# A change to a kernel

A Trainium2 kernel in raw Bass. Each change is traced through the code before it is run; then its result is given, and at the end why.

## The inputs

From the reference program:

~~~python
D_MODEL = 1024
BATCH = 1
SEQ = 256
DEPTH = 1
DEC_BATCH = 8
DEC_SEQ = 1
PAST_LEN = 2048
PAGE_SIZE = 128
N_MEM = 256
CHUNK = 128
A_GROUPS = 4
A_GROUP_DIM = 128
A_WIDTH = A_GROUPS * A_GROUP_DIM
B_PAIRS = ((128, 1), (512, 4), (2048, 16))
B_HEADS_PER_GROUP = 4
B_HEADS = B_HEADS_PER_GROUP * len(B_PAIRS)
B_HEAD_DIM = 64
B_WIDTH = B_HEADS * B_HEAD_DIM
B_OUT = B_HEADS_PER_GROUP * B_HEAD_DIM
BAND_BLOCK = 128
C_HEADS = 4
C_HEAD_DIM = 128
C_WIDTH = C_HEADS * C_HEAD_DIM
N_BRANCH = 3
REL_BUCKETS = 32
REL_MAX_DIST = 2048
N_EXPERTS = 32
TOP_K = 4
D_FF = D_MODEL
SWIGLU_LIMIT = 7.0
SWIGLU_ALPHA = 1.702
MOE_BLOCK = 128
EPS = 1e-6
NEG_INF = -1e30
IN_SPLITS = (B_WIDTH, 2 * B_WIDTH, 3 * B_WIDTH, 3 * B_WIDTH + A_WIDTH, 3 * B_WIDTH + 2 * A_WIDTH, 3 * B_WIDTH + 2 * A_WIDTH + C_WIDTH)
IN_WIDTH = 3 * B_WIDTH + 2 * A_WIDTH + C_WIDTH + N_BRANCH * D_MODEL
kernel_name = 'hybrid_gmlp_dilated_moe_step'
~~~

The reference program's inputs, by name, type and shape:

~~~text
x_prompt: float32 [1, 256, 1024]
x_sample: float32 [8, 1, 1024]
cache_win0_kv: float32 [1, 8, 128, 2, 4, 64]
cache_win1_kv: float32 [1, 8, 512, 2, 4, 64]
cache_win2_kv: float32 [1, 8, 2048, 2, 4, 64]
cache_mem_kv: float32 [1, 8, 256, 2, 4, 128]
mem_prompt: float32 [1, 256, 1024]
rel_bias: float32 [32, 12]
norm_mix: float32 [1, 1024]
norm_mem: float32 [1, 1024]
w_in: float32 [1, 1024, 6912]
ln_v_g: float32 [1, 512]
ln_v_b: float32 [1, 512]
w_spatial: float32 [1, 4, 128, 128]
b_spatial: float32 [1, 4, 128]
w_mem_kv: float32 [1, 1024, 1024]
w_branch_a: float32 [1, 512, 1024]
w_branch_b: float32 [1, 256, 1024]
w_branch_c: float32 [1, 512, 1024]
w_out: float32 [1, 1024, 1024]
norm_ffn: float32 [1, 1024]
w_router: float32 [1, 1024, 32]
b_router: float32 [1, 32]
w_gate_up: float32 [1, 32, 1024, 2048]
b_gate_up: float32 [1, 32, 2048]
w_down: float32 [1, 32, 1024, 1024]
b_down: float32 [1, 32, 1024]
norm_final: float32 [1024]
~~~

## The kernel

This version passes the check below. Parts that the changes do not touch are left out, as marked.

~~~python
import math
from contextlib import ExitStack
import concourse.bass as bass
import numpy as np
from concourse import mybir
F32 = mybir.dt.float32
BF16 = mybir.dt.bfloat16
I32 = mybir.dt.int32
U32 = mybir.dt.uint32
ALU = mybir.AluOpType
ACT = mybir.ActivationFunctionType
AX = mybir.AxisListType
P = 128
D = 1024
KD = D // P
SEQ = 256
NS = 8
NT = SEQ + NS
TILES = ((0, 128), (128, 128), (256, NS))
PAIRS = ((128, 1), (512, 4), (2048, 16))
NG = len(PAIRS)
HPG = 4
NH = NG * HPG
HD = 64
BW = NH * HD
REL_BUCKETS = 32
REL_MAX_DIST = 2048
AG = 4
NM = 256
CH = 4
CD = 128
E = 32
TOPK = 4
EPS = 1e-6
NEG = -1e30
LIMIT = 7.0
ALPHA = 1.702
C_SCALE = 1.0 / math.sqrt(CD)
B_SCALE = 1.0 / math.sqrt(HD)
SLOTS = 64
PASSES = -(-NT // SLOTS)
CHUNKS = KD + KD // 2
ROUND = 2
HALF = NS // 2
VALUE_ROUNDS = {7: 0, 11: 1, 15: 2, 17: 3}
USED = CHUNKS - 2
PAIRED = KD // 2
PARTS = 3
HANK = 384
QO, KO, VO, UO, ZO, CO, GO = 0, BW, 2 * BW, 3 * BW, 3 * BW + 512, 3 * BW + 1024, 3 * BW + 1536
def t5_bucket(dist):
    dist = np.maximum(np.asarray(dist), 0)
    exact = REL_BUCKETS // 2
    ratio = np.log(np.maximum(dist, exact) / exact) / math.log(REL_MAX_DIST / exact)
    large = np.minimum(exact + (ratio * (REL_BUCKETS - exact)).astype(np.int32), REL_BUCKETS - 1)
    return np.where(dist < exact, dist, large).astype(np.int32)
# ... lines 57 to 79 left out
    def cols(w, a, b):
        return w[0, :, a:b].rearrange("(k p) c -> p k c", p=P)
    def whole(w, p):
        return w[0].rearrange("(k p) c -> p k c", p=p)
# ... lines 84 to 92 left out
def schedule():
    s = [("vec",)] + [("memT", k) for k in range(KD)] + [("xn",)] + [("kc", h) for h in range(CH)] + [("xT", k) for k in range(KD)]
    s += [("vc", t) for t in range(2)] + [("kct", t) for t in range(2)]
    s += [("q", m) for m in range(6)] + [("rel", g) for g in range(NG)] + [("sbias",), ("wsp",)] + [("k", m) for m in range(6)]
    s += [("v", t, 0) for t in range(3)] + [("v", t, 1) for t in range(3)]
    s += [("kt", t, n) for t in range(3) for n in range(2)] + [("qc", m) for m in range(4)]
    big = [("zv", t) for t in range(3)] + [("zu", m) for m in range(4)]
    s += [("qs", 0), ("qs", 1), ("qcs",), big[0], ("qrest",), ("vts",), ("qlow",), ("selfb",)]
    big = big[1:]
    for b in range(NS):
        if b == 3:
            s += [("norm_v",)]
        s += [("sk", b), ("skc", b)]
        if b < len(big):
            s += [big[b]]
    s += [("vat",), ("sp", 0), ("sp", 1), ("sp", 2), ("sp", 3), ("slog",)]
    units = [("C", h, t) for t in range(2) for h in range(CH)] + [("B", h, t) for t in range(2) for h in range(HPG)]
    for n in range(len(units) + 2):
        if n < len(units):
            s += [("score", n, units[n])]
        if n < 16:
            s += [("p" if n % 2 == 0 else "g", "a", n // 2)]
        if 1 <= n <= len(units):
            s += [("turn", n - 1, units[n - 1])]
        if n >= 2:
            s += [("mix", n - 2, units[n - 2])]
        if n == 2:
            s += [("stop",)]
# ... lines 121 to 131 left out
            s += [("p", br, m), ("g", br, m)]
    s += [("wos", 0), ("wos", 1), ("wo", 0, 0), ("woz", 0), ("wo", 0, 1), ("woz", 1), ("scale", 0), ("hi", 2), ("hi", 0)]
    s += [("wo", 1, 0), ("xt", 2, 0), ("xt", 0, 0), ("rest", 2), ("wo", 1, 1), ("xt", 0, 1), ("xt", 1, 0), ("scale", 1), ("xt", 1, 1)]
    s += [("rest", 0), ("hi", 1), ("lo", 2), ("rt",), ("rest", 1), ("lg",), ("top",), ("lo", 0), ("lo", 1), ("pos",)]
    return s
ROTATING = {"vec", "wsp", "rel", "sbias", "memT", "kc", "xT", "vc", "kct", "q", "k", "v", "kt", "qc", "qs", "qcs", "vts",
            "selfb", "skc", "zv", "zu", "vat", "sp", "p", "g", "ssum", "svb", "svc", "svbt", "svct", "wos", "wo", "woz", "xt", "rt", "lg", "pos"}
LAST_USE = {("kc", 3): 0, ("vc", 1): 1, ("q", 3): 2, ("k", 1): 3, ("k", 5): 4, ("v", 2, 0): 5, ("v", 2, 1): 6, ("qc", 3): 7,
            ("zv", 2): 8, ("zu", 3): 9}
for _n, _br in enumerate("acb"):
    LAST_USE[("g", _br, 3)] = 10 + 3 * _n
    LAST_USE[("p", _br, 7)] = 11 + 3 * _n
    LAST_USE[("g", _br, 7)] = 12 + 3 * _n
LAST_USE[("wo", 1, 0)] = 19
LAST_USE[("wo", 1, 1)] = 20
NORMED = {2: 0, 0: 1, 1: 2}
ROWS_DONE = {("wo", 0, 0): 1, ("woz", 0): 2, ("wo", 0, 1): 3, ("woz", 1): 4, ("wo", 1, 0): 5, ("wo", 1, 1): 6}
def build(nc, I, C, O):
# ... lines 150 to 155 left out
    with ExitStack() as ctx:
        def sb(name, shape, dt=F32):
            return ctx.enter_context(nc.sbuf_tensor(name, shape, dt))
        def sem(name):
            return ctx.enter_context(nc.semaphore(name))
        weights_at = sb("weights", [P, CHUNKS * 2048])
        scratch = weights_at[:, 0:4 * 2048]
        ring = weights_at[:, 4 * 2048:CHUNKS * 2048]
        def block_view(name, p=P):
            n = block_at[name] % 4
            k = blocks[block_at[name]][1].shape[1]
            c = blocks[block_at[name]][1].shape[2]
            return ring[0:p, n * 4096:n * 4096 + k * c].rearrange("p (k c) -> p k c", k=k)
        def chunk_slot(k):
            return k if k < 4 else 4 + (k - 2) % 8
        def chunk_view(k):
            n = chunk_slot(k)
            return weights_at[:, n * 2048:(n + 1) * 2048]
        kv_b = [scratch[:, n * 1792:n * 1792 + 768].rearrange("p (g c) -> p g c", g=NG) for n in range(2)]
        kv_c = [scratch[:, n * 1792 + 768:(n + 1) * 1792].rearrange("p (t c) -> p t c", t=2) for n in range(2)]
        mixed_s = scratch[0:3 * 32 + HPG, 6656:7424]
        probs = [scratch[:, 3584 + n * 768:3584 + (n + 1) * 768] for n in range(2)]
        probs_t = [scratch[:, 5120 + n * 768:5120 + (n + 1) * 768] for n in range(2)]
        mem_tok = scratch[:, 3584:3584 + 2048].rearrange("p (t c) -> p t c", t=2)
        prod = scratch[:, 6656:6656 + 1024]
        q_parts = scratch[0:PARTS * E, 3584:4224].bitcast(BF16)
        q_mid = scratch[0:NS, 4224:4864].bitcast(BF16)
        q_rest = scratch[0:NS, 4864:6144]
        hT = sb("hT", [P, KD, NT])
        acc = hT
        merged = sb("merged", [P, KD, NT])
        memT = merged[:, :, 0:NM]
        x1 = sb("x1", [P, 3, D])
        hank = x1[:, :, :].rearrange("p t c -> p (t c)").rearrange("p (h k) -> p h k", h=NH)
# ... lines 190 to 207 left out
        ident, triu, before, flip, valid = (sq[:, 0:P], sq[:, P:2 * P], sq[:, 2 * P:3 * P], sq[:, 3 * P:4 * P],
                                            sq[:, 4 * P:4 * P + 3])
        ones = sb("ones", [P, P])
        pick_b = sb("pick_b", [PARTS * E, NS], BF16)
# ... lines 212 to 221 left out
        sels = pair[0:REL_BUCKETS, 0:(NG + 1) * P].rearrange("p (g x) -> p g x", g=NG + 1)
        hrow = scratch[0:HPG, 6656:6656 + NG * HANK].rearrange("p (g x) -> p g x", g=NG)
        stat = sb("stat", [P, 40])
        bn = sb("bn", [P, 3, 6])
        bna = sb("bna", [P, 3, 2])
        flat = merged[:, :, :].rearrange("p k t -> p (k t)")
        qs, slf = flat[0:NS, 0:BW + 512], flat[0:NS, BW + 512:2 * BW + 512]
        sbias = sb("sbias", [P, 2 * NH])
        slog = sb("slog", [NS, NH])
        sdiag = sb("sdiag", [NS, NS, NH])
        samp = sb("samp", [P, NS * NH + NS * 2 * CH])
        sB, sC = samp[:, 0:NS * NH], samp[:, NS * NH:]
        smax = sb("smax", [P, NS * NH + NS * 2 * CH])
# ... lines 235 to 264 left out
        lg = small[:, 0:96].rearrange("p (t e) -> p t e", t=3)
# ... lines 266 to 282 left out
        psum = ctx.enter_context(nc.psum_tensor("psum", [P, 8 * 512], F32))
        bank = [psum[:, n * 512:(n + 1) * 512] for n in range(4)]
        wide = [psum[:, (4 + 2 * n) * 512:(6 + 2 * n) * 512] for n in range(2)]
        p_h, p_hT, p_y, p_x = psum[:, 0:1024], psum[:, 1024:2048].rearrange("p (k s) -> p k s", k=KD), wide[0][:, 0:512], wide[0][:, 512:1024]
        p_a = [[psum[:, n * 512:n * 512 + NT] for n in pair_of] for pair_of in ((2, 3), (6, 7))]
        p_gT = wide[1][:, 0:NT]
        square_out = (wide[1], bT_all, wide[0])
        rel_rows = nc.dram_tensor("rel_rows", [NG, HPG, HANK], F32)
        s_sq, s_vecr, s_wsp, s_rel, s_sels, s_lnw, s_bsp, s_w00 = (sem("in_" + n) for n in (
            "square", "vectors", "wsp", "rel", "sample", "lnw", "bsp", "w00"))
        s_router_in, s_gfin_in, s_brow_in, s_grow_in = sem("in_router"), sem("in_gfin"), sem("in_brow"), sem("in_g_ffn_row")
        s_mem_in = [sem(f"in_mem{t}") for t in range(2)]
        s_x_in, s_xagain = sem("in_x"), sem("in_x_again")
        s_block_in = [sem(f"block_in{n}") for n in range(4)]
# ... lines 297 to 299 left out
        s_taken = [sem(f"taken{n}") for n in range(3)]
        s_done = {n: sem("ready_" + n) for n in (
            "ones", "vec", "wspT", "rel_aug", "hrow", "sbias", "xn", "memn", "memT", "xT", "kcT", "kvc", "q", "k", "v", "ktok", "qc",
            "qs", "vts", "sdiag", "selfb", "sk", "va", "vraw", "uT", "aT", "sexp", "sprob", "parmax", "bs", "cs", "th", "merged",
            "masks", "posm", "bexp", "lgs")}
        s_hstore, s_hank, s_kv_in, s_kv_used, s_out = sem("hankel_stored"), sem("in_hankel"), sem("kv_in"), sem("kv_used"), sem("out")
        s_kvin = [sem(f"kv_in{n}") for n in range(2)]
        s_qzero, s_qhi, s_qrest, s_qmid, s_qlow, s_qspread, s_qread = (
            sem("sample_q_" + n) for n in ("zeroed", "high", "rest", "mid", "low", "spread", "read"))
        s_valin = [sem(f"values_in{n}") for n in range(ROUND)]
        s_smix = sem("sample_mix")
        s_kvout, s_kvcout, s_vaout = sem("out_kv"), sem("out_memkv"), sem("out_chunk_v")
        s_copy = sem("out_shift")
        s_score, s_max, s_exp, s_prob, s_turned, s_pt, s_mixed, s_mixout = (sem("att_" + n) for n in (
            "scores", "max", "exp", "probs", "turned", "probs_t", "mixed", "out"))
# ... lines 315 to 326 left out
        s_finj, s_fin, s_finT = sem("final_turned"), sem("final_rows"), sem("final_added")
        def taken(eng, *s):
            eng.wait_ge(s_taken[job[s] % 3], job[s] // 3 + 1)
        block = ctx.enter_context(nc.Block())
        @block.sync
        def _(sp):
# ... lines 333 to 343 left out
            def shift(g, bs):
                w = PAIRS[g][0]
                if w > 512:
                    src = caches[g][0, bs.start, 1:w].rearrange("w a h c -> (w a h c)").rearrange("(e r x) -> e r x", e=16, r=8)
                    dst = O[6 + g][0, bs.start, 0:w - 1].rearrange("w a h c -> (w a h c)").rearrange("(e r x) -> e r x", e=16, r=8)
                else:
                    src = caches[g][0, bs, 1:w].rearrange("b w a h c -> b (w a h c)").rearrange("b (e x) -> e b x", e=16)
                    dst = O[6 + g][0, bs, 0:w - 1].rearrange("b w a h c -> b (w a h c)").rearrange("b (e x) -> e b x", e=16)
                sp.dma_start(dst, src).then_inc(s_copy, 16)
            for n, (name, src) in enumerate(blocks):
                if n >= 4:
                    sp.wait_ge(s_job, last_job[n - 4])
                sp.dma_start(block_view(name, src.shape[0]), src).then_inc(s_block_in[n % 4], 16)
                if 4 <= n and copies:
                    shift(*copies.pop(0))
                if name == "gc1":
                    sp.wait_ge(s_mixed, 2 * (CH + HPG))
                    sp.dma_start(x1[:, 0:2, :], I["x_prompt"][0].rearrange("(t p) c -> p t c", p=P)).then_inc(s_xagain, 16)
                    sp.dma_start(x1[0:NS, 2, :], I["x_sample"][:, 0, :]).then_inc(s_xagain, 16)
                    sp.wait_ge(s_kvcout, 16)
# ... lines 364 to 367 left out
            def chunk(e, k):
                s = chunk_slot(k)
                if k < KD:
                    src = I["w_gate_up"][0, e, k * P:(k + 1) * P, :]
                    dst = chunk_view(k)
                else:
                    r = (k - KD) * 2 * P
                    src = I["w_down"][0, e, r:r + 2 * P, :].rearrange("(p j) c -> p j c", p=P)
                    dst = chunk_view(k).rearrange("p (j c) -> p j c", j=2)
                sp.dma_start(dst, src).then_inc(s_chunk_in[s], 16)
            def chunk_dyn(e, k):
                s = chunk_slot(k)
                if k < KD:
                    src = I["w_gate_up"][0, bass.ds(e, 1), k * P:(k + 1) * P, :].rearrange("e p c -> p (e c)")
                    dst = chunk_view(k)
                else:
                    r = (k - KD) * 2 * P
                    src = I["w_down"][0, bass.ds(e, 1), r:r + 2 * P, :].rearrange("e (p j) c -> p (e j) c", p=P)
                    dst = chunk_view(k).rearrange("p (j c) -> p j c", j=2)
                sp.dma_start(dst, src).then_inc(s_chunk_in[s], 16)
# ... lines 388 to 394 left out
            def one_expert(n33, n32, e):
                for k in range(CHUNKS):
                    if k == CHUNKS - 1:
                        sp.wait_ge(s_y, n33 + 1)
                    elif k == KD - 1:
                        sp.wait_ge(s_gu, n32 * 2)
                    elif k < KD:
                        sp.wait_ge(s_used, n32 * USED + (k + 1 - USED))
                    else:
                        sp.wait_ge(s_used, n32 * USED + (k - USED))
                    chunk_dyn(e, k)
# ... lines 406 to 422 left out
        def _(pool):
# ... lines 424 to 438 left out
            taken(pool, "rel", NG - 1)
            pool.dma_start(rel_rows[:].rearrange("g h x -> h g x"), hrow).then_inc(s_hstore, 16)
            pool.wait_ge(s_hstore, 16)
            src = bass.AP(rel_rows, 0, [[1, P], [HANK, NH], [1, 2 * P]])
            taken(pool, "xT", KD - 1)
            pool.dma_start(hank, src).then_inc(s_hank, 16)
            nc.gpsimd.memset(q_parts, 0.0).then_inc(s_qzero, 1)
            def stream(a, b, rows_b, rows_c, landed):
                for g, (w, dil) in enumerate(PAIRS):
                    src = caches[g][0, b, :, a].rearrange("(j r) h c -> j r (h c)", r=dil)[:, 0, :]
                    pool.dma_start(rows_b[:, g, :], src).then_inc(landed, 16)
                src = I["cache_mem_kv"][0, b, :, a].rearrange("(t p) h c -> p t (h c)", p=P)
                pool.dma_start(rows_c, src).then_inc(landed, 16)
            def keys(b):
                if b >= 2:
                    pool.wait_ge(s_kv_used, b - 1)
                stream(0, b, kv_b[b % 2], kv_c[b % 2], s_kvin[b % 2])
            def values(b):
                if b < ROUND:
                    pool.wait_ge(s_kv_used, NS - 1 + b)
                else:
                    pool.wait_ge(s_job, job[("svc", b // ROUND - 1)] + 1)
                stream(1, b, kv_b[b % ROUND], kv_c[b % ROUND], s_valin[b % ROUND])
            keys(0)
            keys(1)
            taken(pool, "kct", 1)
            dst = O[5][0, 0].rearrange("(t p) a h c -> p t (a h c)", p=P)
            pool.dma_start(dst, kvc).then_inc(s_kvcout, 16)
            taken(pool, "v", 2, 1)
            taken(pool, "kt", 2, 1)
            for a, rows in ((0, k_tok), (1, v_tok)):
                for g, (w, _) in enumerate(PAIRS):
                    c = slice(g * 256, (g + 1) * 256)
                    first = 0 if w >= SEQ else 1
                    dst = O[2 + g][0, 0, :, a].rearrange("(t p) h c -> p t (h c)", p=P)
                    pool.dma_start(dst, rows[:, first:2, c]).then_inc(s_kvout, 16)
                    pool.dma_start(O[6 + g][0, :, w - 1, a].rearrange("b h c -> b (h c)"), rows[0:NS, 2, c]).then_inc(s_kvout, 16)
            for b in range(2, NS):
                keys(b)
            for b in range(ROUND):
                values(b)
            pool.wait_ge(s_done["va"], 1)
            pool.dma_start(O[9][0, :, 0].rearrange("b g c -> b (g c)"), va[0:NS, 2, :]).then_inc(s_vaout, 16)
            pool.wait_ge(s_done["lgs"], 1)
            nc.gpsimd.partition_all_reduce(smax[:], samp[:], P, bass.bass_isa.ReduceOp.max).then_inc(s_done["parmax"], 1)
            for b in range(ROUND, NS):
                values(b)
            pool.wait_ge(s_job, job[("rt",)] + 1)
            nc.gpsimd.memset(y_tok, 0.0).then_inc(s_yzero, 1)
            nc.gpsimd.memset(acc[:], 0.0).then_inc(s_acczero, 1)
# ... lines 489 to 495 left out
        def _(pe):
            def mm(out, lhsT, rhs, start=True, stop=True, **kw):
                return nc.tensor.matmul(out, lhsT, rhs, start=start, stop=stop, **kw)
            def turn(out, in_, n):
                return nc.tensor.transpose(out, in_, ident[0:n, 0:n])
            landed = set()
            def weights(name):
                n = block_at[name]
                if name not in landed:
                    pe.wait_ge(s_block_in[n % 4], 16 * (n // 4 + 1))
                    landed.add(name)
                return block_view(name, blocks[n][1].shape[0])
            def wide_tile(out, w, m, rhs, kn=KD):
                for k in range(kn):
                    last = mm(out, w[:, k, m * P:(m + 1) * P], rhs[:, k, :], k == 0, k == kn - 1)
                return last
            def row_tile(out, lhs, w, t, n):
                t0, tn = TILES[t]
                for k in range(KD):
                    last = mm(out[0:tn, 0:n], lhs[:, k, t0:t0 + tn], w[:, k, 0:n], k == 0, k == KD - 1)
                return last
            pe.wait_ge(s_sq, 16)
            pe.wait_ge(s_done["ones"], 2)
            for s in steps:
# ... lines 520 to 590 left out
                    taken(pe, "v", 2, 1)
                    for i in range(NH // 2):
                        last = turn(o[:, i * NS:(i + 1) * NS], v_tok[0:NS, 2, i * P:(i + 1) * P], NS)
                elif kind == "selfb":
                    pe.wait_ge(s_done["sdiag"], 1)
                    last = mm(o[:, 0:NS * NH], ones[0:NS, :], sdiag[:].rearrange("p b h -> p (b h)"))
                elif kind == "sk":
                    b, = a
                    if b == 0:
                        pe.wait_ge(s_qmid, 2)
                        pe.wait_ge(s_qlow, 1)
                    if b >= 2:
                        pe.wait_ge(s_qread, b - 1)
                    spread = pick_b[:, b:b + 1].to_broadcast([PARTS * E, P])
                    mm(wide[b % 2][:, 0:512], spread, q_parts[:, 0:512])
                    mm(wide[b % 2][:, 512:BW], spread, q_parts[:, 512:BW]).then_inc(s_qspread, 1)
                elif kind == "skc":
                    last = mm(o, pick_b[:, a[0]:a[0] + 1].to_broadcast([PARTS * E, P]), q_parts[:, BW:BW + 512])
                elif kind == "zv":
                    last = row_tile(o, hT, weights("zv"), a[0], 512)
                elif kind == "zu":
                    last = wide_tile(o[:, 0:NT], weights("zu"), a[0], hT)
                elif kind == "vat":
                    pe.wait_ge(s_done["va"], 1)
# ... lines 615 to 635 left out
                elif kind == "score":
# ... lines 637 to 639 left out
                    if what == "C":
                        mm(wide[0][:, 0:NM], qcT[:, h, t * P:(t + 1) * P], kcT[:, h, :]).then_inc(s_score, 1)
                    else:
                        pe.wait_ge(s_hank, 16)
# ... lines 644 to 701 left out
                elif kind in ("svbt", "svct"):
                    r, = a
                    pe.wait_ge(s_smix, 2 * r + (1 if kind == "svbt" else 2))
                    c0, cn = (0, 2) if kind == "svbt" else (HPG * HD, CH)
                    rows = 32 * (HALF - 1) + HPG
# ... lines 707 to 751 left out
            def gather(count):
                pe.wait_ge(s_p, count)
                for k in range(KD):
                    ks, out = slice(k * P, (k + 1) * P), p_x[:, k * SLOTS:(k + 1) * SLOTS]
                    for t in range(2):
                        for n in range(PARTS):
                            mm(out, xparts[:, n, t, ks], sel_p[:, t, :], t + n == 0, False)
                    last = mm(out, xparts[0:PARTS * E, 0, 2, ks], sel_p[0:PARTS * E, 2, :], False, True)
                last.then_inc(s_gath, 1)
            def scatter(n33, j):
                if j >= 2:
                    pe.wait_ge(s_acc, n33 * KD + 2 * (j - 1))
                cs = slice(j * P, (j + 1) * P)
                mm(p_a[j % 2][0], y_upper[:, cs], gT[0:SLOTS, :])
                mm(p_a[j % 2][1], y_lower[:, cs], gT[SLOTS:2 * SLOTS, :]).then_inc(s_scat, 1)
            def turn_gates():
                for t, (t0, tn) in enumerate(TILES):
                    last = turn(p_gT[:, t0:t0 + tn], sel_g[0:tn, t, :], tn)
                last.then_inc(s_gturn, 1)
            def column_pair(out, stationary, left, right, first, final):
                mm(out[0:SLOTS], stationary, left, first, final, skip_group_check=True)
                return mm(out[SLOTS:2 * SLOTS], stationary, right, first, final, skip_group_check=True)
# ... lines 774 to 849 left out
        def _(dve):
            done = [0]
            def seq(ins):
                done[0] += 1
                ins.then_inc(s_dve, 1)
                dve.wait_ge(s_dve, done[0])
            def rms_scale(r, n, count):
                dve.wait_ge(s_ss, count)
                nc.vector.tensor_scalar(r, r, 1.0 / n, EPS, ALU.mult, ALU.add).then_inc(s_ms, 1)
            V = nc.vector
# ... lines 860 to 870 left out
            for s in steps:
                kind, a = s[0], s[1:]
                if kind in ROTATING:
                    n = job[s]
                    o = bank[n % 3]
                    free = s_taken[n % 3]
                    def ready(n=n):
                        dve.wait_ge(s_job, n + 1)
                    def own(n=n):
                        dve.wait_ge(s_taken[n % 3], n // 3 + 1)
                if kind == "vec":
# ... lines 882 to 884 left out
                elif kind == "wsp":
                    ready()
                    V.tensor_tensor(wspT[:], o.rearrange("p (g i) -> p g i", g=AG),
                                        triu.unsqueeze(1).to_broadcast([P, AG, P]), ALU.mult).then_inc(free, 1)
                    V.tensor_copy(pick_b[:], quarters[0:PARTS * E, 0:NS])
                elif kind == "sbias":
# ... lines 891 to 921 left out
                elif kind in ("qs", "qcs"):
                    c, w = (a[0] * 384, 384) if kind == "qs" else (BW, 512)
                    ready()
                    V.tensor_copy(qs[:, c:c + w], o[0:NS, 0:w]).then_inc(free, 1)
                    own()
                    if kind == "qcs":
                        seq(V.tensor_tensor(slf, qs[:, 0:BW], k_tok[0:NS, 2, :], ALU.mult))
                        seq(V.tensor_reduce(slog[:], slf.rearrange("p (h c) -> p h c", c=HD), AX.X, ALU.add))
                        seq(V.tensor_tensor(slog[:], slog[:], sbias[0:NS, NH:2 * NH], ALU.add))
                        V.tensor_tensor(sdiag[:], ident[0:NS, 0:NS].unsqueeze(2).to_broadcast([NS, NS, NH]),
                                        slog[:].unsqueeze(1).to_broadcast([NS, NS, NH]), ALU.mult).then_inc(s_done["sdiag"], 1)
                elif kind == "qrest":
                    dve.wait_ge(s_qhi, 1)
                    V.tensor_tensor(q_rest, qs, q_parts[0:NS, :], ALU.subtract).then_inc(s_qrest, 1)
                elif kind == "qlow":
                    dve.wait_ge(s_qmid, 1)
                    V.tensor_tensor(q_parts[2 * E:2 * E + NS, :], q_rest, q_mid, ALU.subtract).then_inc(s_qlow, 1)
                elif kind == "vts":
                    ready()
                    V.tensor_copy(vts[:], o[:, 0:NH // 2 * NS].rearrange("p (i b) -> p i b", i=NH // 2)).then_inc(free, 1)
                    own()
                elif kind == "selfb":
                    ready()
                    V.tensor_copy(sself[:], o[:, 0:NS * NH]).then_inc(free, 1)
                    own()
                elif kind == "sk":
                    b, = a
                    dve.wait_ge(s_kvin[b % 2], 64 * (b // 2 + 1))
                    dve.wait_ge(s_qspread, b + 1)
                    V.tensor_tensor(prod[:, 0:BW], kv_b[b % 2].rearrange("p g c -> p (g c)"), wide[b % 2][:, 0:BW], ALU.mult).then_inc(s_qread, 1)
                    dve.wait_ge(s_qread, b + 1)
                    seq(V.tensor_reduce(sB[:, b * NH:(b + 1) * NH], prod[:, 0:BW].rearrange("p (h c) -> p h c", c=HD), AX.X, ALU.add))
                elif kind == "skc":
                    b, = a
                    ready()
                    V.tensor_tensor(prod.rearrange("p (t c) -> p t c", t=2), kv_c[b % 2], o.unsqueeze(1).to_broadcast([P, 2, 512]),
                                        ALU.mult).then_inc(free, 1)
                    own()
                    dve.sem_inc(s_kv_used, 1)
                    seq(V.tensor_reduce(sC[:, b * 8:(b + 1) * 8], prod.rearrange("p (h c) -> p h c", c=CD), AX.X, ALU.add))
                elif kind == "norm_v":
                    taken(dve, "zv", 2)
                    for t, (_, tn) in enumerate(TILES):
                        seq(V.bn_stats(bn[0:tn, t, :], va[0:tn, t, :]))
# ... lines 966 to 977 left out
                elif kind == "vat":
# ... lines 979 to 983 left out
                    V.tensor_tensor(t3, o[:, 0:AG * NS].rearrange("p (g b) -> p g b", g=AG),
                                        w00[:].unsqueeze(2).to_broadcast([P, AG, NS]), ALU.mult).then_inc(free, 1)
                    own()
                    seq(V.tensor_tensor(t3, t3, bsp[:, :, 0:1].to_broadcast([P, AG, NS]), ALU.add))
                    V.tensor_tensor(uT[:, :, SEQ:NT], uT[:, :, SEQ:NT], t3, ALU.mult).then_inc(s_done["aT"], 1)
                elif kind == "sp":
# ... lines 990 to 992 left out
                    V.tensor_tensor(t2, o[:, 0:SEQ].rearrange("p (t i) -> p t i", t=2),
                                        bsp[:, g, :].unsqueeze(1).to_broadcast([P, 2, P]), ALU.add).then_inc(free, 1)
                    own()
                    seq(V.tensor_tensor(uT[:, g, 0:SEQ], uT[:, g, 0:SEQ], tmp[1][:, 0:SEQ], ALU.mult))
# ... lines 997 to 1178 left out
            def count_over():
                n = job[("pos",)]
                seq(V.tensor_reduce(most, bank[n % 3][0:1, 3 * E:4 * E], AX.X, ALU.max))
                V.tensor_copy(over[:], most).then_inc(s_taken[n % 3], 1)
                dve.wait_ge(s_taken[n % 3], n // 3 + 1)
                dve.sem_inc(s_done["posm"], 1)
            def gate_weights():
                dve.wait_ge(s_texp, 1)
                seq(V.tensor_tensor(gw, ex, msk, ALU.mult))
                seq(V.tensor_reduce(gsum, gw, AX.X, ALU.add))
                seq(V.reciprocal(gsum, gsum))
                seq(V.tensor_tensor(gw, gw, gsum.unsqueeze(2).to_broadcast([P, 3, E]), ALU.mult))
                seq(V.tensor_scalar(gws[:], gw, 1.0 / ALPHA, None, ALU.mult))
                seq(V.memset(sel_b, 0.0))
                gate_slots = sel_g.rearrange("p t (a z e) -> p t a z e", a=2, z=2)
                seq(V.memset(sel_g, 0.0))
                V.tensor_copy(gate_slots[:, :, :, 0, :], gw.unsqueeze(2).to_broadcast([P, 3, 2, E])).then_inc(s_pg, 1)
            def select_p(b, e):
                first = iota[:, b * SLOTS:(b + 1) * SLOTS] if isinstance(b, int) else iota[:, bass.ds(b * SLOTS, SLOTS)]
                place = posm[:, :, e:e + 1] if isinstance(e, int) else posm[:, :, bass.ds(e, 1)]
                V.tensor_tensor(sel_p, first.unsqueeze(1).to_broadcast([P, 3, SLOTS]), place.to_broadcast([P, 3, SLOTS]),
                                ALU.is_equal).then_inc(s_p, 1)
            def add_up(n33, j):
                dve.wait_ge(s_scat, n33 * PAIRED + (j + 1))
                for c, part in ((j, 0), (PAIRED + j, 1)):
                    V.tensor_tensor(acc[:, c, :], p_a[j % 2][part], acc[:, c, :], ALU.add).then_inc(s_acc, 1)
# ... lines 1205 to 1245 left out
            for t, (_, tn) in enumerate(TILES):
                dve.wait_ge(s_finj, t + 1)
                V.tensor_tensor(x1[0:tn, t, :], x1[0:tn, t, :], wide[t % 2][0:tn, :], ALU.add).then_inc(s_finT, 1)
            rms_scale(stat[:, 28:31], D, 14)
            dve.wait_ge(s_rt, 6)
# ... lines 1251 to 1256 left out
        def _(act):
            A = nc.scalar
            done = [0]
            def seq(ins):
                done[0] += 1
                ins.then_inc(s_act, 1)
                act.wait_ge(s_act, done[0])
# ... lines 1264 to 1267 left out
            def squares(dst, src, junk):
                A.activation(junk, src, ACT.Square, accum_out=dst).then_inc(s_ss, 1)
# ... lines 1270 to 1281 left out
            for s in steps:
                kind, a = s[0], s[1:]
                if kind in ROTATING:
# ... lines 1285 to 1287 left out
                    def take(out, in_, name, n=n, free=free):
                        act.wait_ge(s_job, n + 1)
                        A.copy(out, in_).then_inc(free, 1)
                if kind == "xn":
                    act.wait_ge(s_ms, 2)
# ... lines 1293 to 1312 left out
                elif kind == "qcs":
                    for x in (("qs", 0), ("qs", 1), ("qcs",)):
                        taken(act, *x)
                    act.wait_ge(s_qzero, 1)
                    A.copy(q_parts[0:NS, :], qs).then_inc(s_qhi, 1)
                elif kind == "qrest":
                    act.wait_ge(s_qrest, 1)
                    A.copy(q_mid, q_rest).then_inc(s_qmid, 1)
                    A.copy(q_parts[E:E + NS, :], q_rest).then_inc(s_qmid, 1)
                elif kind in ("svb", "svc"):
                    c, w = (0, HPG * HD) if kind == "svb" else (HPG * HD, CH * CD)
                    act.wait_ge(s_job, n + 1)
                    if kind == "svb" and a[0] == 2:
                        taken(act, "svct", 0)
                    at = slice(64 * (a[0] % 2), 64 * (a[0] % 2) + 32 * (ROUND - 1) + HPG)
                    A.copy(mixed_s[at, c:c + w], o[at, 0:w]).then_inc(free, 1)
                    if a[0] % 2 == 1:
                        act.wait_ge(free, n // 3 + 1)
# ... lines 1331 to 1355 left out
                elif kind == "turn":
# ... lines 1357 to 1359 left out
                    if n2 >= 2:
                        act.wait_ge(s_mixed, n2 - 1)
                    A.copy(probs_t[n2 % 2][:, 0:w], wide[1][:, 0:w]).then_inc(s_pt, 1)
                elif kind == "g":
                    br_, m = a
# ... lines 1365 to 1369 left out
                elif kind == "wos":
                    act.wait_ge(s_job, n + 1)
                    act.wait_ge(s_bias, 1)
                    A.copy(sample_part[:, a[0], :], o).then_inc(free, 1)
                elif kind in ("wo", "woz"):
                    t, n2 = a if kind == "wo" else (2, a[0])
# ... lines 1376 to 1379 left out
                elif kind == "xt":
                    t, n2 = a
                    t0, tn = TILES[t]
                    if n2 == 1:
                        act.wait_ge(s_job, n + 1)
                        A.copy(rowsT[:, 4:8, t0:t0 + tn], o.rearrange("p (k t) -> p k t", t=tn)).then_inc(free, 1)
                elif kind == "scale":
                    g, = a
# ... lines 1388 to 1396 left out
                elif kind == "rest":
# ... lines 1398 to 1400 left out
                    if t == 2:
                        A.copy(xparts[E:E + NS, 0, 2, :], xr[0:NS, 2, :])
                    A.copy(xparts[0:tn, 1, t, :], xr[0:tn, t, :]).then_inc(s_xmid, 1)
                elif kind == "rt":
                    act.wait_ge(s_job, n + 1)
                    A.copy(lgT[:], o[:, 0:NT]).then_inc(free, 1)
                elif kind == "bias":
                    act.wait_ge(s_brow_in, 16)
                    act.wait_ge(s_vaout, 16)
                    mid = flat_qk.bitcast(BF16)[0:E, 0:2 * D]
                    A.copy(bias[0:E, 0:2 * D], brow).then_inc(s_bhi, 1)
                    act.wait_ge(s_bres, 1)
                    A.copy(mid, brow).then_inc(s_bmid, 1)
                    A.copy(bias[E:2 * E, 0:2 * D], brow).then_inc(s_bmid, 1)
                elif kind == "top":
                    act.wait_ge(s_tmax, 1)
                    A.activation(ex, ex, ACT.Exp).then_inc(s_texp, 1)
                    act.dma_start(gfin, I["norm_final"].rearrange("(a d) -> a d", a=1).to_broadcast([P, D])).then_inc(s_gfin_in, 16)
            def take_x(n33):
                act.wait_ge(s_gath, n33 + 1)
                A.copy(xg, p_x.rearrange("p (k s) -> p k s", k=KD)).then_inc(s_xf, 1)
            def take_gates(n32):
                act.wait_ge(s_gturn, n32 + 1)
                A.copy(gT, p_gT).then_inc(s_gT, 1)
# ... lines 1425 to 1451 left out
_INS = ["x_prompt", "x_sample", "cache_win0_kv", "cache_win1_kv", "cache_win2_kv", "cache_mem_kv", "mem_prompt", "rel_bias", "norm_mix",
        "norm_mem", "w_in", "ln_v_g", "ln_v_b", "w_spatial", "b_spatial", "w_mem_kv", "w_branch_a", "w_branch_b", "w_branch_c", "w_out",
        "norm_ffn", "w_router", "b_router", "w_gate_up", "b_gate_up", "w_down", "b_down", "norm_final"]
_OUTS = [(1, SEQ, D), (NS, 1, D), (1, 1, 128, 2, HPG, HD), (1, 1, 256, 2, HPG, HD), (1, 1, 256, 2, HPG, HD), (1, 1, NM, 2, CH, CD),
         (1, NS, 128, 2, HPG, HD), (1, NS, 512, 2, HPG, HD), (1, NS, 2048, 2, HPG, HD), (1, NS, 1, AG, 128)]
def kernel(**inputs):
# ... lines 1458 to 1461 left out
    for name in _INS:
        a = np.ascontiguousarray(inputs[name])
        arrays[f"in_{name}"] = a
        ins[name] = nc.dram_tensor(f"in_{name}", a.shape, mybir.dt.from_np(a.dtype), kind="ExternalInput").ap()
    for name, a in shape_constants().items():
        arrays[f"const_{name}"] = a
        consts[name] = nc.dram_tensor(f"const_{name}", a.shape, F32, kind="ExternalInput").ap()
    outs = [nc.dram_tensor(f"out_{i}", shape, F32, kind="ExternalOutput").ap() for i, shape in enumerate(_OUTS)]
# ... lines 1470 to 1473 left out
~~~

## The check

Each version is built for the chip and then run in the instruction-level simulator with its race detector on. The run must end, and the outputs must be finite and agree with the reference within bounds. A version can fail by a data race, a semaphore race, a deadlock, NaN or inf, wrong values, a read of memory that it has not written, or a refusal by the build. The simulator fills memory that was never written with NaN and refuses most reads of bytes that still belong to an earlier tile.

## Change 1, to the kernel above

~~~diff
--- before.py
+++ after.py
@@ -41,6 +41,7 @@
 PASSES = -(-NT // SLOTS)
 CHUNKS = KD + KD // 2
 ROUND = 2
+KEYS = 3
 HALF = NS // 2
 VALUE_ROUNDS = {7: 0, 11: 1, 15: 2, 17: 3}
 USED = CHUNKS - 2
@@ -99,19 +100,18 @@
     big = [("zv", t) for t in range(3)] + [("zu", m) for m in range(4)]
     s += [("qs", 0), ("qs", 1), ("qcs",), big[0], ("qrest",), ("vts",), ("qlow",), ("selfb",)]
     big = big[1:]
-    for b in range(NS):
-        if b == 3:
+    s += [("skb", 0), ("skc", 0), ("skb", 1)]
+    for b in range(2, NS):
+        s += [big[b - 2], ("skc", b - 1), ("skb", b), ("sdot", b - 2)]
+        if b == 5:
             s += [("norm_v",)]
-        s += [("sk", b), ("skc", b)]
-        if b < len(big):
-            s += [big[b]]
-    s += [("vat",), ("sp", 0), ("sp", 1), ("sp", 2), ("sp", 3), ("slog",)]
+    s += [("skc", NS - 1), ("vat",), ("sp", 0), ("sp", 1), ("sp", 2), ("sp", 3), ("sdot", NS - 2), ("p", "a", 0), ("sdot", NS - 1), ("g", "a", 0), ("slog",)]
     units = [("C", h, t) for t in range(2) for h in range(CH)] + [("B", h, t) for t in range(2) for h in range(HPG)]
     for n in range(len(units) + 2):
         if n < len(units):
             s += [("score", n, units[n])]
-        if n < 16:
-            s += [("p" if n % 2 == 0 else "g", "a", n // 2)]
+        if n < 14:
+            s += [("p" if n % 2 == 0 else "g", "a", n // 2 + 1)]
         if 1 <= n <= len(units):
             s += [("turn", n - 1, units[n - 1])]
         if n >= 2:
@@ -135,7 +135,7 @@
     s += [("rest", 0), ("hi", 1), ("lo", 2), ("rt",), ("rest", 1), ("lg",), ("top",), ("lo", 0), ("lo", 1), ("pos",)]
     return s
 ROTATING = {"vec", "wsp", "rel", "sbias", "memT", "kc", "xT", "vc", "kct", "q", "k", "v", "kt", "qc", "qs", "qcs", "vts",
-            "selfb", "skc", "zv", "zu", "vat", "sp", "p", "g", "ssum", "svb", "svc", "svbt", "svct", "wos", "wo", "woz", "xt", "rt", "lg", "pos"}
+            "selfb", "zv", "zu", "vat", "sp", "p", "g", "ssum", "svb", "svc", "svbt", "svct", "wos", "wo", "woz", "xt", "rt", "lg", "pos"}
 LAST_USE = {("kc", 3): 0, ("vc", 1): 1, ("q", 3): 2, ("k", 1): 3, ("k", 5): 4, ("v", 2, 0): 5, ("v", 2, 1): 6, ("qc", 3): 7,
             ("zv", 2): 8, ("zu", 3): 9}
 for _n, _br in enumerate("acb"):
@@ -180,7 +180,7 @@
         prod = scratch[:, 6656:6656 + 1024]
         q_parts = scratch[0:PARTS * E, 3584:4224].bitcast(BF16)
         q_mid = scratch[0:NS, 4224:4864].bitcast(BF16)
-        q_rest = scratch[0:NS, 4864:6144]
+        qs, slf = scratch[0:NS, 4864:6144], prod[0:NS, 0:BW]
         hT = sb("hT", [P, KD, NT])
         acc = hT
         merged = sb("merged", [P, KD, NT])
@@ -225,7 +225,8 @@
         bn = sb("bn", [P, 3, 6])
         bna = sb("bna", [P, 3, 2])
         flat = merged[:, :, :].rearrange("p k t -> p (k t)")
-        qs, slf = flat[0:NS, 0:BW + 512], flat[0:NS, BW + 512:2 * BW + 512]
+        kv_b.append(flat[:, 0:768].rearrange("p (g c) -> p g c", g=NG))
+        kv_c.append(flat[:, 768:1792].rearrange("p (t c) -> p t c", t=2))
         sbias = sb("sbias", [P, 2 * NH])
         slog = sb("slog", [NS, NH])
         sdiag = sb("sdiag", [NS, NS, NH])
@@ -287,6 +288,8 @@
         p_a = [[psum[:, n * 512:n * 512 + NT] for n in pair_of] for pair_of in ((2, 3), (6, 7))]
         p_gT = wide[1][:, 0:NT]
         square_out = (wide[1], bT_all, wide[0])
+        spread_b = [w[:, 0:BW] for w in wide]
+        spread_c = bank[3]
         rel_rows = nc.dram_tensor("rel_rows", [NG, HPG, HANK], F32)
         s_sq, s_vecr, s_wsp, s_rel, s_sels, s_lnw, s_bsp, s_w00 = (sem("in_" + n) for n in (
             "square", "vectors", "wsp", "rel", "sample", "lnw", "bsp", "w00"))
@@ -303,9 +306,9 @@
             "qs", "vts", "sdiag", "selfb", "sk", "va", "vraw", "uT", "aT", "sexp", "sprob", "parmax", "bs", "cs", "th", "merged",
             "masks", "posm", "bexp", "lgs")}
         s_hstore, s_hank, s_kv_in, s_kv_used, s_out = sem("hankel_stored"), sem("in_hankel"), sem("kv_in"), sem("kv_used"), sem("out")
-        s_kvin = [sem(f"kv_in{n}") for n in range(2)]
-        s_qzero, s_qhi, s_qrest, s_qmid, s_qlow, s_qspread, s_qread = (
-            sem("sample_q_" + n) for n in ("zeroed", "high", "rest", "mid", "low", "spread", "read"))
+        s_kvin = [sem(f"kv_in{n}") for n in range(KEYS)]
+        s_qzero, s_qhi, s_qrest, s_qmid, s_qlow, s_qspread, s_qspreadc, s_qread = (
+            sem("sample_q_" + n) for n in ("zeroed", "high", "rest", "mid", "low", "spread", "spread_c", "read"))
         s_valin = [sem(f"values_in{n}") for n in range(ROUND)]
         s_smix = sem("sample_mix")
         s_kvout, s_kvcout, s_vaout = sem("out_kv"), sem("out_memkv"), sem("out_chunk_v")
@@ -354,7 +357,7 @@
                 if n >= 4:
                     sp.wait_ge(s_job, last_job[n - 4])
                 sp.dma_start(block_view(name, src.shape[0]), src).then_inc(s_block_in[n % 4], 16)
-                if 4 <= n and copies:
+                if (4 <= n < 8 or 13 <= n) and copies:
                     shift(*copies.pop(0))
                 if name == "gc1":
                     sp.wait_ge(s_mixed, 2 * (CH + HPG))
@@ -450,17 +453,18 @@
                 src = I["cache_mem_kv"][0, b, :, a].rearrange("(t p) h c -> p t (h c)", p=P)
                 pool.dma_start(rows_c, src).then_inc(landed, 16)
             def keys(b):
-                if b >= 2:
-                    pool.wait_ge(s_kv_used, b - 1)
-                stream(0, b, kv_b[b % 2], kv_c[b % 2], s_kvin[b % 2])
+                if b >= KEYS:
+                    pool.wait_ge(s_kv_used, b - KEYS + 1)
+                stream(0, b, kv_b[b % KEYS], kv_c[b % KEYS], s_kvin[b % KEYS])
             def values(b):
                 if b < ROUND:
                     pool.wait_ge(s_kv_used, NS - 1 + b)
                 else:
                     pool.wait_ge(s_job, job[("svc", b // ROUND - 1)] + 1)
                 stream(1, b, kv_b[b % ROUND], kv_c[b % ROUND], s_valin[b % ROUND])
-            keys(0)
-            keys(1)
+            taken(pool, "vc", 1)
+            for b in range(KEYS):
+                keys(b)
             taken(pool, "kct", 1)
             dst = O[5][0, 0].rearrange("(t p) a h c -> p t (a h c)", p=P)
             pool.dma_start(dst, kvc).then_inc(s_kvcout, 16)
@@ -473,7 +477,7 @@
                     dst = O[2 + g][0, 0, :, a].rearrange("(t p) h c -> p t (h c)", p=P)
                     pool.dma_start(dst, rows[:, first:2, c]).then_inc(s_kvout, 16)
                     pool.dma_start(O[6 + g][0, :, w - 1, a].rearrange("b h c -> b (h c)"), rows[0:NS, 2, c]).then_inc(s_kvout, 16)
-            for b in range(2, NS):
+            for b in range(KEYS, NS):
                 keys(b)
             for b in range(ROUND):
                 values(b)
@@ -594,18 +598,21 @@
                 elif kind == "selfb":
                     pe.wait_ge(s_done["sdiag"], 1)
                     last = mm(o[:, 0:NS * NH], ones[0:NS, :], sdiag[:].rearrange("p b h -> p (b h)"))
-                elif kind == "sk":
+                elif kind == "skb":
                     b, = a
                     if b == 0:
                         pe.wait_ge(s_qmid, 2)
                         pe.wait_ge(s_qlow, 1)
                     if b >= 2:
-                        pe.wait_ge(s_qread, b - 1)
+                        pe.wait_ge(s_qread, 2 * (b - 2) + 1)
                     spread = pick_b[:, b:b + 1].to_broadcast([PARTS * E, P])
-                    mm(wide[b % 2][:, 0:512], spread, q_parts[:, 0:512])
-                    mm(wide[b % 2][:, 512:BW], spread, q_parts[:, 512:BW]).then_inc(s_qspread, 1)
+                    mm(spread_b[b % 2][:, 0:512], spread, q_parts[:, 0:512])
+                    mm(spread_b[b % 2][:, 512:BW], spread, q_parts[:, 512:BW]).then_inc(s_qspread, 1)
                 elif kind == "skc":
-                    last = mm(o, pick_b[:, a[0]:a[0] + 1].to_broadcast([PARTS * E, P]), q_parts[:, BW:BW + 512])
+                    b, = a
+                    if b >= 1:
+                        pe.wait_ge(s_qread, 2 * (b - 1) + 2)
+                    mm(spread_c, pick_b[:, b:b + 1].to_broadcast([PARTS * E, P]), q_parts[:, BW:BW + 512]).then_inc(s_qspreadc, 1)
                 elif kind == "zv":
                     last = row_tile(o, hT, weights("zv"), a[0], 512)
                 elif kind == "zu":
@@ -925,6 +932,7 @@
                     V.tensor_copy(qs[:, c:c + w], o[0:NS, 0:w]).then_inc(free, 1)
                     own()
                     if kind == "qcs":
+                        dve.wait_ge(s_hstore, 16)
                         seq(V.tensor_tensor(slf, qs[:, 0:BW], k_tok[0:NS, 2, :], ALU.mult))
                         seq(V.tensor_reduce(slog[:], slf.rearrange("p (h c) -> p h c", c=HD), AX.X, ALU.add))
                         seq(V.tensor_tensor(slog[:], slog[:], sbias[0:NS, NH:2 * NH], ALU.add))
@@ -932,10 +940,10 @@
                                         slog[:].unsqueeze(1).to_broadcast([NS, NS, NH]), ALU.mult).then_inc(s_done["sdiag"], 1)
                 elif kind == "qrest":
                     dve.wait_ge(s_qhi, 1)
-                    V.tensor_tensor(q_rest, qs, q_parts[0:NS, :], ALU.subtract).then_inc(s_qrest, 1)
+                    V.tensor_tensor(qs, qs, q_parts[0:NS, :], ALU.subtract).then_inc(s_qrest, 1)
                 elif kind == "qlow":
                     dve.wait_ge(s_qmid, 1)
-                    V.tensor_tensor(q_parts[2 * E:2 * E + NS, :], q_rest, q_mid, ALU.subtract).then_inc(s_qlow, 1)
+                    V.tensor_tensor(q_parts[2 * E:2 * E + NS, :], qs, q_mid, ALU.subtract).then_inc(s_qlow, 1)
                 elif kind == "vts":
                     ready()
                     V.tensor_copy(vts[:], o[:, 0:NH // 2 * NS].rearrange("p (i b) -> p i b", i=NH // 2)).then_inc(free, 1)
@@ -944,19 +952,17 @@
                     ready()
                     V.tensor_copy(sself[:], o[:, 0:NS * NH]).then_inc(free, 1)
                     own()
-                elif kind == "sk":
+                elif kind == "sdot":
                     b, = a
-                    dve.wait_ge(s_kvin[b % 2], 64 * (b // 2 + 1))
+                    dve.wait_ge(s_kvin[b % KEYS], 64 * (b // KEYS + 1))
                     dve.wait_ge(s_qspread, b + 1)
-                    V.tensor_tensor(prod[:, 0:BW], kv_b[b % 2].rearrange("p g c -> p (g c)"), wide[b % 2][:, 0:BW], ALU.mult).then_inc(s_qread, 1)
-                    dve.wait_ge(s_qread, b + 1)
+                    V.tensor_tensor(prod[:, 0:BW], kv_b[b % KEYS].rearrange("p g c -> p (g c)"), spread_b[b % 2], ALU.mult).then_inc(s_qread, 1)
+                    dve.wait_ge(s_qread, 2 * b + 1)
                     seq(V.tensor_reduce(sB[:, b * NH:(b + 1) * NH], prod[:, 0:BW].rearrange("p (h c) -> p h c", c=HD), AX.X, ALU.add))
-                elif kind == "skc":
-                    b, = a
-                    ready()
-                    V.tensor_tensor(prod.rearrange("p (t c) -> p t c", t=2), kv_c[b % 2], o.unsqueeze(1).to_broadcast([P, 2, 512]),
-                                        ALU.mult).then_inc(free, 1)
-                    own()
+                    dve.wait_ge(s_qspreadc, b + 1)
+                    V.tensor_tensor(prod.rearrange("p (t c) -> p t c", t=2), kv_c[b % KEYS], spread_c.unsqueeze(1).to_broadcast([P, 2, 512]),
+                                    ALU.mult).then_inc(s_qread, 1)
+                    dve.wait_ge(s_qread, 2 * b + 2)
                     dve.sem_inc(s_kv_used, 1)
                     seq(V.tensor_reduce(sC[:, b * 8:(b + 1) * 8], prod.rearrange("p (h c) -> p h c", c=CD), AX.X, ALU.add))
                 elif kind == "norm_v":
@@ -1317,8 +1323,8 @@
                     A.copy(q_parts[0:NS, :], qs).then_inc(s_qhi, 1)
                 elif kind == "qrest":
                     act.wait_ge(s_qrest, 1)
-                    A.copy(q_mid, q_rest).then_inc(s_qmid, 1)
-                    A.copy(q_parts[E:E + NS, :], q_rest).then_inc(s_qmid, 1)
+                    A.copy(q_mid, qs).then_inc(s_qmid, 1)
+                    A.copy(q_parts[E:E + NS, :], qs).then_inc(s_qmid, 1)
                 elif kind in ("svb", "svc"):
                     c, w = (0, HPG * HD) if kind == "svb" else (HPG * HD, CH * CD)
                     act.wait_ge(s_job, n + 1)
~~~

### Trace

1. The hunks in order.
- `KEYS = 3` is new.
- `schedule()` replaces `sk`/`skc` pairs by `skb`, `skc` and a delayed `sdot`. `norm_v` moves, and `("p","a",0)` and `("g","a",0)` move ahead of `slog`.
- `skc` leaves `ROTATING`, so it no longer takes a job number or a bank among 0 to 2.
- `qs` moves from `merged` to scratch 4864:6144 and replaces `q_rest`; `slf` moves into `prod`.
- `kv_b[2]` and `kv_c[2]` lie in `flat[:, 0:1792]`, which is `merged`.
- `spread_b` is the two `wide` pairs, banks 4 to 7; `spread_c` is bank 3.
- `s_kvin` gains a third semaphore and `s_qspreadc` is new. `s_qread` now counts two per sample.
- `shift` copies run for n in 4..7 and from 13.
- `keys`/`values` rotate over three and two slots, behind `taken(pool, "vc", 1)`.
- The PE, DVE and ACT handlers change to match.

2. Does the third key slot overwrite live bytes of `merged`? `memT = merged[:, :, 0:NM]` shares them. The pool waits for `taken(pool, "vc", 1)` first. The list places `vc` after every `kc`, and the drain of the last `vc` job follows that job's matmuls. Whether `kct` reads `memT` is in left-out lines; its name and the semaphore `kcT` point to transposes of `kcT`. Nothing printed contradicts the slot.

3. Does the earlier `g a 0`, which may write `merged`, destroy keys? Slot 2 holds samples 2 and 5. `sdot 5` precedes `g a 0` on DVE, while samples 6 and 7 use slots 0 and 1. The merge code is left out, but the slot is already dead there.

4. Key slots: `keys(3)` waits `s_kv_used >= 1`, `keys(5)` waits 3, `keys(7)` waits 5. Sample 7 goes to slot 1, last used by sample 4, whose increment is number 5. `sdot 7` waits `s_kvin[1] >= 64 * (7 // 3 + 1) = 192`, three streams of four DMAs at 16 each (1, 4, 7). The DMA page of the Trainium skill warns that transfers in flight on one semaphore may fill a count early; here the next stream into a slot is issued only after the previous one was consumed, so the count is exact. `values(0)` waits 7, when sample 6 has left slot 0; `values(1)` waits 8. These agree.

5. `qs` in place. ACT copies `qs` to `q_parts[0:NS]` and increments `s_qhi`; DVE waits it and subtracts into `qs`; ACT waits `s_qrest` and writes `q_mid` and the middle part; `qlow` waits `s_qmid >= 1` and reads `qs` and `q_mid`. The ranges 3584:4224, 4224:4864 and 4864:6144 are disjoint, and 1280 columns equal `BW + 512`. `slf` in `prod` shares bytes with `hrow`; the added `dve.wait_ge(s_hstore, 16)` closes that.

6. Order of the new PE and DVE steps, first trips. The list starts `skb 0, skc 0, skb 1`, then for b = 2: `big[0], skc 1, skb 2, sdot 0`.
- PE: `skb 0` needs `s_qmid` 2 and `s_qlow` 1, which come from earlier DVE and ACT steps. `skc 0` has no wait of its own kind. `skb 1` likewise. The `big[0]` job is issued, then `skc 1` waits `s_qread >= 2*(1-1)+2 = 2`.
- DVE: it can pass `big[0]`, which ACT drains, and reach `sdot 0`. That step needs `s_qspread >= 1` and `s_qspreadc >= 1`, both issued. It gives `s_qread` 1, then 2.
So PE is released, and `skb 2` needs only 1.

7. Middle and last trips of the loop. At b = 5, PE meets `big[3]`, then `skc 4` waiting 8, which is the second increment of `sdot 3`, and `sdot 3` needs `skc 3`, issued in the trip before. `big[3]`, which ACT drains, is issued before `skc 4`. At b = 7, PE issues `big[5]`, then `skc 6` waits `2*5+2 = 12`, given by `sdot 5`, which DVE reaches right after `big[5]`. `skb 7` waits `2*5+1 = 11`. All of these advance, because each rotating job that DVE meets ahead of `sdot b-2` stands before `skc b-1` on PE.

8. Does the same hold after the loop? The tail reads `[("skc", NS - 1), ("vat",), ("sp", 0), ... ("sp", 3), ("sdot", NS - 2), ...]`. On PE the next step is `skc 7`:
`if b >= 1: pe.wait_ge(s_qread, 2 * (b - 1) + 2)`, so it waits for 14.
`s_qread` is incremented only in `sdot`, twice each. `sdot 0` to `sdot 5` give 12. Values 13 and 14 come from `sdot 6` alone, that is `("sdot", NS - 2)`.

9. Can DVE reach `sdot 6` while PE stands at `skc 7`? DVE walks the same list: after `sdot 5` come `vat` and `sp 0` to `sp 3`, then `sdot 6`. The `vat` handler reads `o[:, 0:AG * NS]`, the bank that PE's `vat` job fills, and releases it with `then_inc(free, 1)`. Its opening lines are left out, but that read must be preceded by a wait on `s_job` for the `vat` job, as `ready()` provides for rotating kinds. PE issues the `vat` job only after `skc 7`. The `sp` handlers likewise read rotating banks filled by PE jobs later still.

10. Is there another way out? PE has one in-order instruction stream, and the wait is on its sequencer, so `vat` cannot overtake it. No other printed line touches `s_qread`: the old single increments were in the replaced `sk`. `norm_v` stands at b = 5 and does not matter. The cycle is therefore PE `skc 7` → DVE `sdot 6` → DVE `vat` → PE `vat` → PE `skc 7`.

11. Remaining places. `score 0` writes `wide[0]`, which `sdot 6` reads. Its opening lines are left out, and `p a 0` and `g a 0` recycle only banks released by `sp 1` and `sp 2`, ahead of `sdot 6` on DVE. However, PE reaches `score 0` only through `skc 7`, whose wait of 14 covers that read, so no race follows there. `spread_c` users after the samples are partly left out.

12. Weighing. The buffers, key counts and in-place subtraction hold on the printed lines. The circular wait in steps 8 to 10 occurs on every schedule and precedes any output. The forecast is a deadlock: PE held at `skc 7` with `s_qread` at 12, DVE held at `vat`.

Verdict before the run: it deadlocks (chance of passing: 4 in 100).

### Result

The version deadlocked.

~~~text
DeadlockException: Deadlock detected!
simulate(): machine quiescent with 20 timeline(s) still parked — deadlock:
  core 0 I-1054: parked on SemWait { wait: SyncWait { sync_type: semaphore, id: 189, ant_name: Some("sample_q_read"), wait_mode: sem_ge_imm, wait_value: Some(14), wait_reg: None }, receive_overhead_ns: 29 }
  core 0 I-2716: parked on SemWait { wait: SyncWait { sync_type: semaphore, id: 133, ant_name: Some("job_done"), wait_mode: sem_ge_imm, wait_value: Some(71), wait_reg: None }, receive_overhead_ns: 7 }
  core 0 I-3584: parked on SemWait { wait: SyncWait { sync_type: semaphore, id: 133, ant_name: Some("job_done"), wait_mode: sem_ge_imm, wait_value: Some(77), wait_reg: None }, receive_overhead_ns: 8 }
[cut]
~~~

## Trying a fix

Steps 8 to 10 of the trace found this fault. The message's `sample_q_read` parked on 14 is PE at `skc 7`; `job_done` parked on 71 is very likely DVE at `vat`, and 77 the later wait for `g a 0`. The repair must give `sdot 6` no rotating job behind `skc 7`.

~~~diff
--- before.py
+++ after.py
@@ -106,5 +106,5 @@
         if b == 5:
             s += [("norm_v",)]
-    s += [("skc", NS - 1), ("vat",), ("sp", 0), ("sp", 1), ("sp", 2), ("sp", 3), ("sdot", NS - 2), ("p", "a", 0), ("sdot", NS - 1), ("g", "a", 0), ("slog",)]
+    s += [("vat",), ("sp", 0), ("sp", 1), ("sp", 2), ("sp", 3), ("skc", NS - 1), ("sdot", NS - 2), ("p", "a", 0), ("sdot", NS - 1), ("g", "a", 0), ("slog",)]
     units = [("C", h, t) for t in range(2) for h in range(CH)] + [("B", h, t) for t in range(2) for h in range(HPG)]
     for n in range(len(units) + 2):
~~~

PE now issues `vat` and all four `sp` jobs before it waits for 14 at `skc 7`, so DVE can drain them and reach `sdot 6`. `skc 7` still precedes `p a 0`, `sdot 7` and `score 0`, so the reads of `spread_c` and `wide[0]` stay guarded, and job numbers do not change. The remaining risk is a race or wrong values in left-out attention, merge or copy lines that the deadlock hid; it looks moderate. Chance of passing: 84 in 100.

The patched version passed the check.

The run confirms that the cycle is gone and that the race, wrong value or copy fault which the forecast feared in left-out lines does not appear; it was not run on a chip. The patch cures the fault and adds no wait. It gives up only the early place of `skc 7` on PE, now behind `vat` and the `sp` jobs. By the printed waits, moving `sdot 6` ahead of `vat` would also break the cycle; no run tested that.

## Why change 1 failed

The rule comes from the code and the message: each engine runs its stream in order, so a wait can be met only if its supplier needs nothing placed behind it. Before the change `sk` and `skc` had their PE and DVE halves at the same list entries, so DVE had no later job to pass before it gave `s_qread`. A chip would hang too, as the hang page of the Trainium skill names unsatisfiable semaphore waits as a cause.

The trace in hindsight. The forecast was right. Steps 8 to 10 decided it. The message confirms the value required; the 12 of step 8 follows from the code, since the message does not print the semaphore's value.

Step 11 holds on the banks: the three jobs before `p a 0` are `sp 1`, `sp 2`, `sp 3`, so by `n % 3` `p a 0` and `g a 0` reuse the banks of `sp 1` and `sp 2`, and the printed `sp` handler releases each with `then_inc(free, 1)` ahead of `sdot 6`. Step 12 is false where it says that the circular wait "precedes any output": the pool stores `kvc` into `O[5]` after `taken(pool, "kct", 1)`, a job that stands before `skc 7` in the list, so that store does not depend on the cycle. The forecast does not rest on it.

Steps 2, 3, 9 and 11 rested partly on left-out lines. The passing run of the patched version settles the doubts of steps 2 and 3 for the simulator.

To carry over. When a step list shared by several in-order engines is reordered, take each new wait on one engine, find the step that supplies its last increment, and check that the supplying engine meets no earlier step that needs work placed after that wait.
